# A change to a kernel

A Trainium2 kernel in raw Bass. Each change is traced through the code before it is run; then its result is given, and at the end why.

## The inputs

From the reference program:

~~~python
D_MODEL = 2048
BATCH = 1
SEQ = 256
DEPTH = 1
DEC_BATCH = 8
DEC_SEQ = 8
PAST_LEN = 1024
PAGE_SIZE = 128
HEAD_DIM = 64
RW_WIDTH = D_MODEL // 2
RW_HEADS = RW_WIDTH // HEAD_DIM
AT_WIDTH = D_MODEL - RW_WIDTH
AT_HEADS = AT_WIDTH // HEAD_DIM
MIX_WIDTH = RW_WIDTH + AT_WIDTH
DECAY_LORA = 64
ICLR_LORA = 64
GATE_LORA = 128
GN_EPS = 64e-5
IDX_HEADS = 16
IDX_DIM = 64
TOPK_MAX = 256
Q_BLOCK = 128
N_BUCKETS = 32
MAX_DISTANCE = 128
MEM_TOKENS = 256
X_HEADS = 4
X_HEAD_DIM = 128
X_WIDTH = X_HEADS * X_HEAD_DIM
N_GROUPS = 4
EXPERTS_PER_GROUP = 8
N_EXPERTS = N_GROUPS * EXPERTS_PER_GROUP
TOP_K_EXPERT = 2
D_EXPERT = 512
MOE_BLOCK = 64
NORM_EPS = 1e-6
RW_SPLITS = [RW_WIDTH, 2 * RW_WIDTH, 3 * RW_WIDTH, 3 * RW_WIDTH + DECAY_LORA, 3 * RW_WIDTH + DECAY_LORA + ICLR_LORA]
RW_PROJ = 3 * RW_WIDTH + DECAY_LORA + ICLR_LORA + GATE_LORA
AT_PROJ = 3 * AT_WIDTH + IDX_HEADS * IDX_DIM + IDX_DIM + IDX_HEADS
PROJ_WIDTH = RW_PROJ + AT_PROJ
~~~

The reference program's inputs, by name, type and shape:

~~~text
x_prompt: float32 [1, 256, 2048]
x_sample: float32 [8, 8, 2048]
mem_prompt: float32 [1, 256, 2048]
cache_k: float32 [1, 80, 128, 16, 64]
cache_v: float32 [1, 80, 128, 16, 64]
cache_idx_k: float32 [1, 80, 128, 64]
page_table: int32 [8, 8]
state_wkv: float32 [1, 8, 16, 64, 64]
state_shift: float32 [1, 8, 3328]
cache_mem_k: float32 [1, 8, 256, 4, 128]
cache_mem_v: float32 [1, 8, 256, 4, 128]
g_mix: float32 [1, 2048]
w_in: float32 [1, 2048, 7504]
mu_shift: float32 [1, 3328]
rw_w0: float32 [1, 1024]
rw_w2: float32 [1, 64, 1024]
rw_a0: float32 [1, 1024]
rw_a2: float32 [1, 64, 1024]
rw_g2: float32 [1, 128, 1024]
rw_kk: float32 [1, 1024]
rw_ka: float32 [1, 1024]
rw_rk: float32 [1, 16, 64]
rw_ln_g: float32 [1, 1024]
rw_ln_b: float32 [1, 1024]
w_out: float32 [1, 2048, 2048]
g_cross: float32 [1, 2048]
g_mem: float32 [1, 2048]
w_cq: float32 [1, 2048, 512]
w_ck: float32 [1, 2048, 512]
w_cv: float32 [1, 2048, 512]
w_co: float32 [1, 512, 2048]
g_ffn: float32 [1, 2048]
w_rg: float32 [1, 2048, 4]
b_rg: float32 [1, 4]
w_re: float32 [1, 2048, 32]
b_re: float32 [1, 32]
w_e1: float32 [1, 32, 2048, 512]
w_e3: float32 [1, 32, 2048, 512]
w_e2: float32 [1, 32, 512, 2048]
rel_bias: float32 [32, 16]
g_final: float32 [2048]
~~~

## The kernel

This version passes the check below. Parts that the changes do not touch are left out, as marked.

~~~python
import math
from contextlib import ExitStack
import numpy as np
import concourse.bass as bass
from concourse import mybir
F32 = mybir.dt.float32
I32 = mybir.dt.int32
ALU = mybir.AluOpType
ACT = mybir.ActivationFunctionType
AXX = mybir.AxisListType.X
P = 128
D = 2048
KT = D // P
SP_, SS = 256, 64
TOK = SP_ + SS
DB, T = 8, 8
TILES = [(0, 128), (128, 128), (256, 64)]
HD = 64
NH = 16
HP = NH // 2
RWT = 26
RWP = RWT * P
ATC = 4176
ATT = 33
# ... lines 25 to 31 stand in the diff
XW, XH, MEM = 512, 4, 256
NE, NG, EPG, DE = 32, 4, 8, 512
EPS = 1e-6
SLOTS = 64
RING = 6
GN_EPS = 64e-5
TOPK_P, TOPK_S = 64, 256
REV = 1536
PRM_ORDER = [("mu_shift", 26), ("g_mix", 16), ("rw_w0", 8), ("rw_a0", 8), ("rw_kk", 8), ("rw_ka", 8), ("rw_rk", 8),
             ("rw_ln_g", 8), ("rw_ln_b", 8), ("g_cross", 16), ("PAD", 14), ("g_ffn", 16), ("g_mem", 16)]
PRM = {}
_at = 0
for _n, _k in PRM_ORDER:
    PRM[_n] = (_at, _k)
    _at += _k
PRM_GROUPS = (P - PRM.pop("PAD")[1], _at - P)
def consts():
    p = np.arange(P)
    out = {}
    ident = np.eye(P, dtype=np.float32)
    bones = (p[:, None] // HD == p[None, :] // HD).astype(np.float32)
    def chunk_masks(m, c):
        s, t = np.arange(m)[:, None], np.arange(m)[None, :]
        same = s // c == t // c
        return np.stack([same & (s < t), same & (s <= t)], 1), same & (t < s)
    ab16, lo16 = chunk_masks(64, CP)
    ab8, lo8 = chunk_masks(64, CS)
# ... lines 59 to 69 stand in the diff
        where[n] = (at, a.shape[1])
        at += a.shape[1]
        parts.append(a)
    out["c_main"] = np.ascontiguousarray(np.concatenate(parts, 1))
    to_head = np.stack([2 * j + p[:, None] // HD == np.arange(NH)[None, :] for j in range(HP)], 1)
    out["c_heads"] = np.ascontiguousarray(np.concatenate([to_head.reshape(P, -1), pad(to_head.transpose(2, 1, 0))], 1).astype(np.float32))
    q = np.arange(2 * P)
    cn = np.where(np.arange(SP_)[None, :] <= q[:, None], 0, NEG).reshape(2, P, SP_).transpose(1, 0, 2)
    bq = np.arange(SS)
    cns = np.where((bq[:, None] // T == bq[None, :] // T) & (bq[None, :] % T <= bq[:, None] % T), 0, NEG)
    hq = np.arange(P)
    rep = np.stack([(bq[:, None] // T == b) & (bq[:, None] % T == hq[None, :] % T) for b in range(DB)], 1)
    reph = np.zeros((P, P))
    reph[64:80] = np.arange(NH)[:, None] == hq[None, :] // T
    dqq = hq[:, None] % T == bq[None, :] % T
    at, parts = 0, []
    for n, a in [("cn", cn), ("cns", pad(cns)), ("rep", pad(rep)), ("reph", reph), ("dqq", dqq), ("iota", p[:, None])]:
        a = a.reshape(P, -1).astype(np.float32)
        where[n] = (at, a.shape[1])
        at += a.shape[1]
        parts.append(a)
    out["c_dsa"] = np.ascontiguousarray(np.concatenate(parts, 1))
    at, parts = 0, []
    for n, a in [("ones", np.ones((P, P))), ("upto", p[:, None] <= p[None, :]), ("iota_slots", np.broadcast_to(np.arange(SLOTS), (P, SLOTS)))]:
        a = a.reshape(P, -1).astype(np.float32)
# ... lines 95 to 97 left out
    out["c_moe"] = np.ascontiguousarray(np.concatenate(parts, 1))
    dist = np.maximum(PAST + T - 1 - np.arange(REV), 0)
    far = 16 + (np.log(np.maximum(dist, 1).astype(np.float32) / np.float32(16)) / np.float32(np.log(8.0)) * np.float32(16)).astype(np.int32)
    bucket = np.where(dist < 16, dist, np.minimum(far, 31))
    out["c_bkt"] = (np.arange(32)[:, None] == bucket[None, :]).astype(np.float32)
# ... lines 103 to 108 left out
def view(flat, at, *dims, rows=P):
    letters = "abcdef"[:len(dims)]
    z = flat[0:rows, at:at + math.prod(dims)]
    return z.rearrange(f"p ({' '.join(letters)}) -> p {' '.join(letters)}", **dict(zip(letters[1:], dims[1:]))) if len(dims) > 1 else z
def build(nc, I, O, C):
    st = ExitStack()
    with st:
# ... lines 116 to 121 left out
        cw = lambda n: cm[:, CW[n][0]:CW[n][0] + CW[n][1]]
# ... lines 123 to 126 left out
        xf = x1[:, :, :].rearrange("p t d -> p (t d)")
# ... lines 128 to 133 left out
        with ExitStack() as work_scope:
            work = work_scope.enter_context(nc.sbuf_tensor("work", [P, 16384], F32))
            wf = work[:, :]
            A = {"xf": xf, "wf": wf, "x1": x1, "s_rv": sems.lasting("bias_rows_out"), "s_aop": sems.lasting("prompt_attention_out"),
# ... lines 138 to 140 left out
            with ExitStack() as tmp:
# ... lines 142 to 146 left out
                S.update(vtp=view(xf, 0, 2, AT), aop=view(xf, 2048, HP, SP_), ikw=view(xf, 5632, 3, 80), fa=view(wf, 0, ATT, TOK), ik2=view(wf, 10560, TOK),
                         iqs=view(wf, 10880, DB, HP, 2, T), wts=view(wf, 11904, 576), nm=view(wf, 12480, 2, SP_))
# ... lines 149 to 158 left out
            with ExitStack() as tmp:
                al = lambda n, s, d=F32: tmp.enter_context(nc.sbuf_tensor(n, s, d))
                R = {"t": [al(f"t{i}", [P, HP, TOK])[:, :, :] for i in range(1, 7)] + [al("ar", [P, 2, HP, TOK])], **A}
# ... lines 162 to 213 left out
def norm_to_features(ph, tag, x, sizes, gain, ht, wait_x, tb, scratch, out=None, by_row=False):
    nc, pool_dma_sem, sem, bank, cm, cw, pcol, prm, fr, retire = ph
# ... lines 216 to 228 left out
    def dve(v):
        v.memset(eps, EPS).then_inc(eps_set, 1)
        def scale(t):
# ... lines 232 to 235 left out
            src, dst = x[:m, t, :], out[:m, t, :]
            if by_row:
                src, dst = src.rearrange("m (p k) -> m k p", p=P), dst.rearrange("m (k p) -> m k p", p=P)
            v.tensor_scalar(dst, src, stats[:m, 3, t:t + 1], None, ALU.mult).then_inc(hrm, 1)
        scale(0)
        for t, m in enumerate(sizes):
            for q in range(KT // 4):
# ... lines 243 to 245 left out
                v.tensor_tensor(ht[:, 4 * q:4 * q + 4, 128 * t:128 * t + m],
                                bank[tb[q % 2]][:, 0:4 * m].rearrange("p (a m) -> p a m", a=4),
                                gain[:, 4 * q:4 * q + 4].unsqueeze(2).to_broadcast([P, 4, m]), ALU.mult).then_inc(tpr, 1)
# ... lines 249 to 261 left out
PCH = 256
IQ0, K0, V0, Q0 = 1, 9, 17, 25
FILL_SELECT, FILL_PROMPT, FILL_PROMPT0 = KT * (ATT - K0), 112, 16
class Projection:
    def __init__(self, sems, bank, w, ht, fa, fr, win):
# ... lines 267 to 272 left out
        self.dst = [fa[:80, 32, :]] + [fa[:, i, :] for i in at_tiles[1:]] + [fr[:, i, :] for i in range(RWT)]
        self.width = [80] + [P] * (self.n - 1)
        self.cols = [(RWP + 4096, 80)] + [(RWP + P * i, PCH) for i in at_tiles[1::2]] + [(P * i, PCH) for i in range(0, RWT, 2)]
# ... lines 276 to 278 left out
    def free_chunks(self, tiles):
        last = lambda c: max(n for n in range(self.n) if self.chunk[n] == c)
        return len([c for c in range(len(self.cols)) if c < 2 or last(c - 2) < tiles])
    def load(self, sp, upto):
        while self.sp_at < min(upto, len(self.cols)):
# ... lines 284 to 286 left out
            col, width = self.cols[c]
            sp.dma_start(self.w[:, c % 2, :, 0:width], self.win[:, :, col:col + width]).then_inc(self.s_w[c % 2], 16)
# ... lines 289 to 304 left out
    def take(self, a, upto):
        while self.act_at < min(upto, self.n):
            n = self.act_at
            a.wait_ge(self.made, n + 1)
            a.activation(self.dst[n], self.bank[self.bank_no[n]][:self.width[n], 0:TOK], ACT.Copy).then_inc(self.taken, 1)
            self.act_at += 1
def project(ph, I, C, pj, rev_d, tp_d, bs_d, S):
    nc, pool_dma_sem, sem, bank, cm, cw, pcol, prm, fr, retire = ph
    ht, ss, cd, pti, ki, ci = S["ht"], S["ss"], S["cd"], S["pti"], S["ki"], I["cache_idx_k"][0]
    frf = fr[:, :, :].rearrange("p n c -> p (n c)")
    x = view(S["wf"], 0, 3, D)
# ... lines 316 to 340 left out
    with nc.Block() as block:
        @block.sync
        def _(sp):
# ... lines 344 to 356 left out
            sp.dma_start(pti[:, :], I["page_table"].rearrange("b n -> (b n)").unsqueeze(0)).then_inc(s_pt, 16)
# ... lines 358 to 415 left out
MEMX, MEMW, MEMT = 3200, (7296, 0), 11392
def load_recurrent_constants(sp, I, C, S):
    wf, s_lora = S["wf"], S["s_lora"]
    sp.dma_start(view(wf, LORA["w2a2"], NH * HD, rows=64), I["rw_w2"][0]).then_inc(s_lora, 16)
    sp.dma_start(wf[64:P, LORA["w2a2"]:LORA["w2a2"] + NH * HD], I["rw_a2"][0]).then_inc(s_lora, 16)
    sp.dma_start(view(wf, LORA["heads"], CONSTS["c_heads"].shape[1]), C["c_heads"]).then_inc(s_lora, 16)
    sp.dma_start(view(wf, MEMX, 2, D), I["mem_prompt"][0].rearrange("(t p) d -> p t d", p=P)).then_inc(S["s_memx"], 16)
    sp.dma_start(view(wf, LORA["g2"], NH * HD), I["rw_g2"][0]).then_inc(s_lora, 16)
def load_memory_weights(sp, I, S, c):
    dst = view((S["wf"], S["xf"])[c % 2], MEMW[c % 2], KT, PCH)
    src = I[("w_ck", "w_cv")[c // 2]][0].rearrange("(kt p) n -> p kt n", p=P)[:, :, PCH * (c % 2):PCH * (c % 2) + PCH]
    sp.dma_start(dst, src).then_inc(S["s_wm"][c % 2], 16)
def rwkv_prepare(ph, I, O, C, mkv_d, R):
    nc, pool_dma_sem, sem, bank, cm, cw, pcol, prm, fr, retire = ph
# ... lines 430 to 435 left out
    w2a2, g2, heads = view(wf, LORA["w2a2"], NH * HD), view(wf, LORA["g2"], NH * HD), view(wf, LORA["heads"], CONSTS["c_heads"].shape[1])
    mx, mw, mt = view(wf, MEMX, 2, D), [view((wf, R["xf"])[i], MEMW[i], KT, PCH) for i in range(2)], view(wf, MEMT, KT, MEM)
    mkv = view(R["xf"], 4096, 2, 2, XW)
# ... lines 439 to 451 left out
    bc = lambda name, n=8: pcol(name)[:, 0:n].unsqueeze(2).to_broadcast([P, n, TOK])
    with nc.Block() as block:
# ... lines 454 to 466 left out
        def _(v):
# ... lines 468 to 481 left out
            d(v.tensor_scalar(t1, t1, -float(np.exp(-0.5)), None, ALU.mult))
# ... lines 483 to 487 left out
            for j in range(HP):
                ins = v.tensor_tensor_scan(t3[:, j, :], cw("scan"), t1[:, j, :], 0.0, ALU.mult, ALU.add)
# ... lines 490 to 500 left out
            for src, dst in ((t4, t1), (kk, t2)):
                for a, b, c in ((0, SP_, CP), (SP_, TOK, CS)):
                    n = (b - a) // c
                    cut = lambda z: z[:, :, a:b].rearrange("p h (n c) -> p h n c", c=c)
                    end = t6[:, :, a + c - 1:b:c].unsqueeze(3).to_broadcast([P, HP, n, c])
                    d(v.tensor_tensor(cut(dst), cut(src), end, ALU.mult))
        @block.scalar
        def _(a):
            a.activation(fr[0:64, 24, :], fr[0:64, 24, :], ACT.Tanh).then_inc(squashed, 1)
            a.activation(fr[:, 25, :], fr[:, 25, :], ACT.Sigmoid).then_inc(squashed, 1)
            def take(n, dst, func, bias=0.0):
                a.wait_ge(z_made, n + 1)
                a.activation(dst, bank[n % 4][:, 0:TOK], func, **({} if func == ACT.Copy else {"bias": bias})).then_inc(z_read, 1)
# ... lines 514 to 603 left out
                    lhs, rhs = {"decay": (w2a2[0:64, c], fr[0:64, 24, :]), "iclr": (w2a2[64:P, c], fr[64:P, 24, :]),
                                "bonus": (cw("bones"), t5[:, j, :]),
                                "gate": (g2[:, c], fr[:, 25, :])}[kind]
                    if n >= 4:
                        e.wait_ge(z_read, n - 3)
                    e.matmul(bank[n % 4][:, 0:TOK], lhs, rhs, start=True, stop=True).then_inc(z_made, 1)
                    n += 1
                    memory({"decay": 0, "iclr": 2, "bonus": 1, "gate": 1}[kind])
            memory(KT * 8 - at[0])
def rwkv_core(ph, I, O, ao_d, R):
    nc, pool_dma_sem, sem, bank, cm, cw, pcol, prm, fr, retire = ph
    t1, t2, t3, t4, t5, t6, ar = R["t"]
    yt = t3
    kk, vv = fr[:, 8:16, :], fr[:, 16:24, :]
    with ExitStack() as tmp:
        al = lambda n, s, d=F32: tmp.enter_context(nc.sbuf_tensor(n, s, d))
        sta = al("sta", [P, 4, HD])
        ends = al("ends", [P, HP, SP_ // CP + 8])
    wf, xf = R["wf"], R["xf"]
# ... lines 623 to 629 stand in the diff
    so = t6f[0:HD, 16 * HD:32 * HD].rearrange("p (s a x) -> p s a x", s=2, a=4)
    stb = t6f[:, 32 * HD:36 * HD].rearrange("p (a i) -> p a i", a=4)
    stt = t6f[:, 36 * HD:40 * HD].rearrange("p (a i) -> p a i", a=4)
    ends_ready = sem("ends_ready")
    tm_made, tm_read, ab_made, ab_read = sem("tm_made"), sem("tm_read"), sem("ab_made"), sem("ab_read")
    akv_made, x_begun, xm_made, x_added = sem("akv_made"), sem("x_begun"), sem("xm_made"), sem("x_added")
    sq_made, sq_read, bv_spread, w_spread = sem("sq_made"), sem("sq_read"), sem("bv_spread"), sem("w_spread")
    map_made, map_read, add_read, qy_read = sem("map_made"), sem("map_read"), sem("add_read"), sem("qy_read")
    qy_made, add_made = sem("qy_made"), sem("add_made")
    st_ready, ser_made, y_read, si_turned = sem("state_ready"), sem("step_made"), sem("y_read"), sem("si_turned")
    si_in = [sem("si_in0"), sem("si_in1")]
# ... lines 641 to 652 stand in the diff
    EXPORTS = [(hg, b) for hg in range(2) for b in list(range(DB)) + [None]]
    def quads():
        k = 0
        for gi, (hg, ti) in enumerate(GROUPS):
            t0, m = TILES[ti]
            for q in range(1 if ti == 2 else 2):
                yield k, 2 * gi + q, gi, hg, ti, t0, m, q, 4 * hg + 2 * q
                k += 1
    def taken(buf, f, ti, i):
        if ti == 2:
            return buf[:, f // 2 % 2, 2 * (f % 2) + i, :, :].unsqueeze(2)
        return buf[:, f // 2 % 2, 2 * (f % 2):2 * (f % 2) + 2, E * i:E * i + E, :]
    def counts():
        xs, sq = [0], [0]
        for k, f0, gi, hg, ti, t0, m, q, hp in quads():
            xs.append(xs[-1] + NIT[ti])
            sq.append(sq[-1] + 2 * NIT[ti] - 3)
        return xs, sq
    def places(ti, q, spot):
        return (2 * spot, 2 * spot + 1) if ti == 2 else (8 * q + spot,)
    def parts(gi, place):
        if gi == 0:
            return
        hg, ti = GROUPS[gi - 1]
# ... lines 677 to 684 left out
        elif odd and c % (CP // 16) == CP // 16 - 1:
            yield "step", gi - 1, c // (CP // 16)
# ... lines 687 to 689 left out
    with nc.Block() as block:
# ... lines 691 to 698 left out
                    sp.dma_start(si[:, n % 2, :, :], I["state_wkv"][0, b, 8 * hg:8 * hg + 8].rearrange("h i j -> i h j")).then_inc(si_in[n % 2], 16)
                    n += 1
            nq = len(list(quads()))
            sp.wait_ge(ab_made, 6 * nq)
            sp.dma_start(fr[:, 8:16, :], ao_d).then_inc(R["s_ao"], 16)
            sp.wait_ge(qy_made, nq)
            load_high_rows(sp, I, R, 0)
            retire(sp)
        @block.gpsimd
        def _(g):
            n = [0]
            def send(gi, places):
                for place in places:
                    for part, cg, c in parts(gi, place):
                        if part != "export":
                            continue
                        hg, b = EXPORTS[n[0]]
                        n[0] += 1
                        g.wait_ge(so_read, n[0])
# ... lines 718 to 727 stand in the diff
                            ins = g.tensor_tensor(dst[:, v_, :, :], tms[:, v_, col, :].unsqueeze(1).to_broadcast([P, 8, HD]), em, ALU.mult)
                            if v_ % 2:
# ... lines 730 to 739 stand in the diff
        def _(a):
            ns = 0
            n = [0]
            def chain(gi, place):
                for part, cg, c in parts(gi, place):
                    if part == "export":
                        a.wait_ge(so_turned, n[0] + 1)
                        if n[0] >= 2:
                            a.wait_ge(so_out[n[0] % 2], 16 * (n[0] // 2))
                        a.activation(so[:, n[0] % 2, :, :], bank[CHB][:HD, :].rearrange("i (a x) -> i a x", a=4), ACT.Copy).then_inc(so_read, 1)
                        n[0] += 1
            for k, f0, gi, hg, ti, t0, m, q, hp in quads():
                for p_ in range(2):
                    a.wait_ge(tm_made, 2 * k + p_ + 1)
                    if k:
                        a.wait_ge(qy_made, k)
                    a.activation(tm[:, p_, :, :], bank[p_][:, :].rearrange("t (c x) -> t c x", c=4), ACT.Copy).then_inc(tm_read, 1)
                a.wait_ge(tm_read, 2 * k + 2)
                if ti == 2:
                    a.activation(xx[:, :, 0:HD], tms[:, :, 0, :], ACT.Copy).then_inc(x_begun, 1)
                else:
                    a.activation(xx[:, :, 0:HD], tm[:, :, 0, :].rearrange("t a (p j) -> t a p j", p=2), ACT.Copy).then_inc(x_begun, 1)
                for place in places(ti, q, 0):
                    chain(gi, place)
                a.wait_ge(akv_made, k + 1)
# ... lines 765 to 771 stand in the diff
                        a.wait_ge(sq_made, ns + 1)
# ... lines 773 to 779 stand in the diff
                    a.wait_ge(map_made, f + 1)
                    for i in range(2):
                        ins = a.activation(taken(mts, f, ti, i), bank[MAPB[i]][:, 0:(8 if ti == 2 else 2 * E) * HD].rearrange("p (a b j) -> p a b j", a=(8 if ti == 2 else 2), j=HD), ACT.Copy)
                    ins.then_inc(map_read, 1)
                for place in places(ti, q, 6) + places(ti, q, 7):
                    chain(gi, place)
            for place in range(16):
                chain(NGR, place)
        @block.vector
        def _(v):
            d = chain_of(v, cch)
            n = {"step": 0, "ready": 0, "load": 0, "export": 0}
            v.tensor_copy(ends[:, :, 0:SP_ // CP], t6[:, :, CP - 1:SP_:CP]).then_inc(ends_ready, 1)
            v.tensor_copy(ends[:, :, SP_ // CP:], t6[:, :, SP_ + CS - 1::CS]).then_inc(ends_ready, 1)
            v.wait_ge(ends_ready, 2)
            def chain(gi, place):
                for part, cg, c in parts(gi, place):
                    hg, ti = GROUPS[cg]
                    t0, _ = TILES[ti]
                    C = CP if ti < 2 else CS
# ... lines 800 to 803 left out
                    if part == "load" or (ti == 0 and c == 0):
                        if n["export"]:
                            v.wait_ge(so_turned, n["export"])
                        if part == "load":
                            n["load"] += 1
                            v.wait_ge(si_turned, n["load"])
                            v.tensor_copy(sta[:, :, :], bank[CHB][:, 4 * CP:4 * CP + 4 * HD].rearrange("p (a i) -> p a i", a=4)).then_inc(st_ready, 1)
# ... lines 811 to 816 left out
                    end = ends[:, 4 * hg:4 * hg + 4, t0 // CP + c].unsqueeze(2).to_broadcast([P, 4, HD])
# ... lines 818 to 821 left out
                    dst = sta if ti < 2 else stb
                    if ti == 2 and n["export"]:
                        v.wait_ge(so_turned, n["export"])
                    v.tensor_tensor(dst[:, :, :], stt[:, :, :], bank[CHB][:, 4 * CP:4 * CP + 4 * HD].rearrange("p (a i) -> p a i", a=4), ALU.add).then_inc(st_ready, 1)
# ... lines 826 to 830 left out
            for k, f0, gi, hg, ti, t0, m, q, hp in quads():
                two = cw("ab16" if ti < 2 else "ab8").rearrange("s (a t) -> s a t", a=2)
                low = cw("lo16" if ti < 2 else "lo8")
                for i in range(2 if ti == 2 else 0):
                    v.wait_ge(ab_made, 6 * k + 2 * i + 2)
                    v.tensor_tensor((ab, ak)[i][:, :, :, 0:m], bank[2 + 2 * i][:, :].rearrange("s (h a t) -> s h a t", h=4, a=2),
                                    two.unsqueeze(1).to_broadcast([P, 4, 2, m]), ALU.mult).then_inc(ab_read, 2)
                if ti == 2:
                    v.wait_ge(ab_made, 6 * k + 6)
                    v.tensor_tensor(a1[:, :, 0:m], bank[6][:, 0:4 * m].rearrange("s (h t) -> s h t", h=4),
                                    low.unsqueeze(1).to_broadcast([P, 4, m]), ALU.mult).then_inc(ab_read, 2)
                for i in range(4 if ti < 2 else 0):
                    v.wait_ge(ab_made, 6 * k + i + 1)
                    dst = (ab, ak)[i // 2]
                    v.tensor_tensor(dst[:, i % 2::2, :, 0:SS],
                                    bank[2 + i][:, 0:4 * SS].rearrange("s (h a t) -> s h a t", h=2, a=2),
                                    two.unsqueeze(1).to_broadcast([P, 2, 2, SS]), ALU.mult).then_inc(ab_read, 1)
                for i in range(2 if ti < 2 else 0):
                    v.wait_ge(ab_made, 6 * k + 5 + i)
                    v.tensor_tensor(a1[:, i::2, 0:SS], bank[(6, 1)[i]][:, 0:2 * SS].rearrange("s (h t) -> s h t", h=2),
                                    low.unsqueeze(1).to_broadcast([P, 2, SS]), ALU.mult).then_inc(ab_read, 1)
                for place in places(ti, q, 0):
                    chain(gi, place)
                v.wait_ge(x_begun, 2 * k + 2)
                nit = NIT[ti]
                for it in range(nit):
                    v.wait_ge(xm_made, x_at[k] + it + 1)
                    v.tensor_tensor(xx[:, :, :], xx[:, :, :], bank[it % 2][:, :].rearrange("t (h x) -> t h x", h=4), ALU.add).then_inc(x_added, 1)
                    if it < 4:
                        for place in places(ti, q, it + 1):
                            chain(gi, place)
                    v.wait_ge(x_added, x_at[k] + it + 1)
# ... lines 863 to 874 stand in the diff
                for f in range(f0, f0 + nf):
                    v.wait_ge(add_made, f + 1)
                    for i in range(2):
                        ins = v.tensor_copy(taken(nns, f, ti, i), bank[ADDB[i]][:, 0:(8 if ti == 2 else 2 * E) * HD].rearrange("p (a b j) -> p a b j", a=(8 if ti == 2 else 2), j=HD))
                    ins.then_inc(add_read, 1)
                for place in places(ti, q, 6):
                    chain(gi, place)
                v.wait_ge(qy_made, k + 1)
                if ti == 2:
                    v.tensor_tensor(qys[:, gi % 2, 0, :, 0:m], bank[QYB][:, 0:4 * m].rearrange("p (a t) -> p a t", a=4), ar[:, 1, hp:hp + 4, t0:t0 + m],
                                    ALU.add).then_inc(qy_read, 2)
                    v.tensor_copy(qys[:, gi % 2, 1, :, 0:m], bank[QYB][:, 4 * m:8 * m].rearrange("p (a t) -> p a t", a=4)).then_inc(qy_read, 2)
                for r in range(2 if ti < 2 else 0):
                    part, got = slice(SS * r, SS * r + SS), bank[QYH[r]][:, 0:4 * SS].rearrange("p (b a t) -> p b a t", b=2, a=2)
                    v.tensor_tensor(qys[:, gi % 2, 0, 2 * q:2 * q + 2, part], got[:, 0], ar[:, 1, hp:hp + 2, t0 + SS * r:t0 + SS * r + SS], ALU.add)
                    v.tensor_copy(qys[:, gi % 2, 1, 2 * q:2 * q + 2, part], got[:, 1]).then_inc(qy_read, 1)
                for place in places(ti, q, 7):
                    chain(gi, place)
                v.wait_ge(add_read, f0 + nf)
                v.wait_ge(qy_read, 2 * f0 + 2 * nf)
# ... lines 895 to 897 left out
        def _(e):
            n = {"step": 0, "ready": 0, "load": 0, "export": 0}
            half = lambda z, h: z[HD * (h % 2):HD * (h % 2) + HD]
            def chain(gi, place):
                for part, cg, c in parts(gi, place):
                    hg, ti = GROUPS[cg]
                    C = CP if ti < 2 else CS
# ... lines 905 to 916 left out
                    if part == "load":
                        nb = n["load"]
                        e.wait_ge(si_in[nb % 2], 16 * (nb // 2 + 1))
                        for p_ in range(4):
                            ins = e.transpose(bank[CHB][:, 4 * CP + p_ * HD:4 * CP + (p_ + 1) * HD],
# ... lines 922 to 925 left out
                    elif part == "step":
                        for p_ in range(4):
                            for h in (0, 1):
                                e.matmul(half(bank[CHB][:, 4 * CP + p_ * HD:4 * CP + (p_ + 1) * HD], h), half(mts[:, buf, p_, c, :], h),
                                         half(sta[:, p_, :], h), start=True, stop=True)
                        for p_ in range(4):
                            for h in (0, 1):
                                ins = e.matmul(half(bank[CHB][:, p_ * C:(p_ + 1) * C], h), half(sta[:, p_, :], h),
                                               half(qys[:, buf, 0, p_, C * c:C * (c + 1)], h), start=True, stop=True)
# ... lines 935 to 943 left out
            for k, f0, gi, hg, ti, t0, m, q, hp in quads():
                tok = slice(t0, t0 + m)
                cols = lambda h: slice(HD * (h % 2), HD * (h % 2) + HD)
                for b in range(2):
                    for i, src in enumerate((ar[:, 0], t1, t2, vv)):
                        if ti < 2:
                            ins = e.transpose(bank[b][:, i * P:(i + 1) * P], src[:, hp + b, tok], ident)
                        else:
                            for p_ in (2 * b, 2 * b + 1):
                                for r in (0, 1):
                                    c = HD * (4 * (p_ % 2) + i)
                                    ins = e.matmul(half(bank[b][:, c:c + HD], r), half(src[:, hp + p_, tok], r), half(ident, r)[:, HD * r:HD * r + HD],
                                                   start=True, stop=True)
                    ins.then_inc(tm_made, 1)
                if k:
                    e.wait_ge(map_read, f0)
                    e.wait_ge(add_read, f0)
                    e.wait_ge(qy_read, 2 * f0)
                for i, src in enumerate((t4, kk)):
                    for h in range(4):
                        if ti < 2:
                            for r in (0, 1):
                                ins = e.matmul(half(bank[2 + 2 * i + h % 2][:, (h // 2) * P:(h // 2 + 1) * P], r), half(src[:, hp + h // 2, tok], h)[:, SS * r:SS * r + SS],
                                               half(ar[:, :, hp + h // 2, tok], h)[:, :, SS * r:SS * r + SS], start=True, stop=True)
                            if h >= 2:
                                ins.then_inc(ab_made, 1)
                        else:
                            for r in (0, 1):
                                ins = e.matmul(half(bank[2 + 2 * i][:, 2 * m * h:2 * m * (h + 1)], r), half(src[:, hp + h, tok], r),
                                               half(ar[:, :, hp + h, tok], r), start=True, stop=True)
                    if ti == 2:
                        ins.then_inc(ab_made, 2)
                e.wait_ge(tm_read, 2 * k + 2)
                for h in range(4):
                    if ti < 2:
                        for r in (0, 1):
                            ins = e.matmul(half(bank[(6, 1)[h % 2]][:, (h // 2) * SS:(h // 2 + 1) * SS], r), half(ar[:, 0, hp + h // 2, tok], h)[:, SS * r:SS * r + SS],
                                           half(t4[:, hp + h // 2, tok], h)[:, SS * r:SS * r + SS], start=True, stop=True)
                        if h >= 2:
                            ins.then_inc(ab_made, 1)
                    else:
                        for r in (0, 1):
                            ins = e.matmul(half(bank[6][:, m * h:m * (h + 1)], r), half(ar[:, 0, hp + h, tok], r), half(t4[:, hp + h, tok], r),
# ... lines 987 to 991 left out
                def each(out, lhs, rhs):
                    e.matmul(half(out, 0), half(lhs, 0), half(rhs, 0), start=True, stop=True)
                    return e.matmul(half(out, 1), half(lhs, 1), half(rhs, 1), start=True, stop=True)
                vh = (lambda h: tm[:, h // 2, 3, cols(h)]) if ti < 2 else (lambda h: tms[:, h, 3, :])
# ... lines 996 to 1001 left out
                nit = NIT[ti]
                for it in range(nit):
                    if it:
                        e.wait_ge(x_added, x_at[k] + it)
                        e.wait_ge(sq_read, sq_at[k] + min(2 * it, 2 * nit - 3))
                    up = (lambda h: ab[:, h, 0, 0:SS]) if it == 0 else (lambda h: pw[:, (it - 1) % 2, 0, h, 0:SS])
                    lo = (lambda h: a1[:, h, 0:SS]) if it == 0 else (lambda h: pw[:, (it - 1) % 2, 1, h, 0:SS])
                    for h in range(4):
                        ins = each(bank[it % 2][:, h * P:(h + 1) * P], up(h), xx[:, h, :])
                    ins.then_inc(xm_made, 1)
                    if it < nit - 1:
                        for h in range(4):
                            ins = each(bank[SQB[it][0]][:, h * SS:(h + 1) * SS], lo(h), up(h))
                        ins.then_inc(sq_made, 1)
                    if it < nit - 2:
                        for h in range(4):
                            ins = each(bank[SQB[it][1]][:, h * SS:(h + 1) * SS], up(h), lo(h))
                        ins.then_inc(sq_made, 1)
                    if it < 4:
                        for place in places(ti, q, it + 1):
                            chain(gi, place)
                for spot in range(nit + 1, 5):
# ... lines 1024 to 1047 stand in the diff
                        for p_ in (2 * b, 2 * b + 1):
                            ins = each(bank[MAPB[p_ % 2]][:, :], xx[:, p_, 0:HD], bxs[:, p_, :, :])
                        ins.then_inc(map_made, 1)
                        if b:
                            e.wait_ge(add_read, f0 + 1)
# ... lines 1053 to 1059 stand in the diff
                                    ins = e.matmul(half(bank[ADDB[p_ % 2]][:, :], r), half(tms[:, p_, 1 + i, :], r),
                                                   half((wx, vxs)[i][:, p_, :, :], r), start=(i == 0), stop=(i == 1))
                        ins.then_inc(add_made, 1)
                for place in places(ti, q, 6):
                    chain(gi, place)
                e.wait_ge(map_read, f0 + (2 if ti == 2 else 1))
                for turn in ((0, 1), (2, 3)) if ti < 2 else ((0,), (1,), (2,), (3,)):
                    for i in range(3):
                        for h in turn:
                            lhs, rhs = ((xx[:, h, 0:HD], ab), (xx[:, h, HD:P], ab), (vh(h), ak))[i]
                            if ti < 2:
                                for r in (0, 1):
                                    out = half(bank[QYH[r]][:, (2 * (i > 0) + h // 2) * SS:(2 * (i > 0) + h // 2 + 1) * SS], h)
                                    ins = e.matmul(out, half(lhs, r), half(rhs[:, h, 1, 0:SS], r), start=(i < 2), stop=(i != 1))
                            else:
                                out = bank[QYB][:, (4 * (i > 0) + h) * m:(4 * (i > 0) + h + 1) * m]
                                for r in (0, 1):
                                    ins = e.matmul(half(out, r), half(lhs, r), half(rhs[:, h, 1, 0:m], r), start=(i < 2), stop=(i != 1))
                ins.then_inc(qy_made, 1)
# ... lines 1079 to 1088 left out
def load_high_rows(sp, I, R, c):
    src = I["w_out"][0].rearrange("(kt p) n -> p kt n", p=P)[:, KT // 2:, CH * c:CH * c + CH]
    sp.dma_start(view(R["wf"], 0, 2, KT, CH)[:, 1 - c, KT // 2:, :], src).then_inc(R["s_whigh"][c], 16)
def early_products(e, bank, fr, R, at, count):
    w = view(R["wf"], 0, 2, KT, CH)
# ... lines 1094 to 1109 left out
def rwkv_finish(ph, I, O, C, R):
    nc, pool_dma_sem, sem, bank, cm, cw, pcol, prm, fr, retire = ph
# ... lines 1112 to 1115 left out
    heads = view(t4.rearrange("p a b -> p (a b)"), 0, CONSTS["c_heads"].shape[1])
    w = view(R["wf"], 0, 2, KT, CH)
    hs = HeadSums(heads)
    nr = R["al"]("gnroot", [NH, TOK])
    bc = lambda name: pcol(name)[:, 0:8].unsqueeze(2).to_broadcast([P, 8, TOK])
# ... lines 1121 to 1185 left out
def dsa_select(ph, I, O, pj, rev_d, tp_d, bs_d, S):
    nc, pool_dma_sem, sem, bank, cm, cw, pcol, prm, fr, retire = ph
# ... lines 1188 to 1199 left out
    rl, acc, rln, wsc = view(S["xf"], 4096, 2, SP_), view(S["xf"], 4608, 2, SP_), view(S["xf"], 5120, DB, SS), view(S["xf"], 5872, 2, NH)
    sc, turns = view(S["wf"], 12992, KEYS, rows=SS), view(S["wf"], 14080, 2, KEYS)
# ... lines 1202 to 1212 left out
    cols = KEY_COLS[0:2]
    spread_q = lambda b: iqs[:, b, :, :, :].rearrange("p h a q -> p (h a q)")
    tail = K0 + 3 + 4
    with nc.Block() as block:
# ... lines 1217 to 1241 left out
        def _(g):
            for b in range(DB):
                if b >= 2:
                    g.wait_ge(kit_made, 2 * (b - 1))
                g.tensor_copy(kd[:, b % 2, :, :, :], ki[:, b, :, :].unsqueeze(2).to_broadcast([P, NPG, 2, HD])).then_inc(kd_done, 1)
# ... lines 1247 to 1308 left out
        def _(a):
# ... lines 1310 to 1329 left out
            for b in range(DB):
                for i, (c0, c1) in enumerate(cols):
# ... lines 1332 to 1339 left out
            for g, (t, t0, m, c, kind, o) in enumerate(groups):
                a.wait_ge(kt_made, g + 1)
                if kind == "k":
                    if t == 2 and o == 0:
                        a.wait_ge(s_kv[0], 48)
                    dst = ktok[:m, t % 2, o * P:o * P + 512]
                else:
                    dst = vtp[:, t, o * P:o * P + 512] if t < 2 else vts[:, o * P:o * P + 512]
                a.activation(dst, bank[g % 2][:m, :], ACT.Copy).then_inc(kt_read, 1)
# ... lines 1349 to 1351 left out
        def _(v):
# ... lines 1353 to 1378 left out
            for qt in range(2):
# ... lines 1380 to 1385 left out
                top_mask(v, d, scp, m8, turns[:, 0, 0:nk], turns[:, 1, 0:nk], cum[:, 0:nk], one[:, 0:1].to_broadcast([P, nk]), need, TOPK_P, nm[:, qt, 0:nk], P)
# ... lines 1387 to 1390 left out
            for i, (c0, c1) in enumerate(cols):
# ... lines 1392 to 1395 left out
            top_mask(v, d, sc[:, :], m8, turns[0:SS, 0, :], turns[0:SS, 1, :], cum[0:SS, :], one[0:SS, 0:1].to_broadcast([SS, KEYS]), need, TOPK_S, nms[:, :], SS)
# ... lines 1397 to 1416 left out
def dsa_prompt(ph, I, O, pj, tp_d, ao_d, S):
    nc, pool_dma_sem, sem, bank, cm, cw, pcol, prm, fr, retire = ph
# ... lines 1419 to 1422 left out
    bp, lg, pt = view(S["wf"], 12992, 2, 2, SP_), view(S["wf"], 14016, 2, 2, SP_), view(S["wf"], 15040, 2, 4, P)
    s_bp = [sem("bias_in0"), sem("bias_in1")]
    bm_done, qk_made, lg_done, mx_done, ex_done, rc_done = [sem("p_" + n) for n in ("bm", "qk", "logits", "max", "exp", "recip")]
    nrm, pt_made, pt_read, o_made, o_read, qkn_done = [sem("p_" + n) for n in ("norm", "turned", "taken", "o", "o_read", "sample_qk_kept")]
    units = [(qt, hp) for qt in range(2) for hp in range(HP)]
    fill = (FILL_PROMPT - FILL_PROMPT0) // len(units) // 2
    def normalize(g, n):
        nk = P * (units[n][0] + 1)
        g.wait_ge(rc_done, n + 1)
        g.tensor_tensor(lg[:, n % 2, :, 0:nk], lg[:, n % 2, :, 0:nk], sm[:, 2, n % 2, :].unsqueeze(2).to_broadcast([P, 2, nk]), ALU.mult).then_inc(nrm, 1)
# ... lines 1433 to 1439 left out
    with nc.Block() as block:
# ... lines 1441 to 1455 left out
        def _(g):
            for n, (qt, hp) in enumerate(units):
                nk = P * (qt + 1)
                g.wait_ge(s_bp[n % 2], 16 * (n // 2 + 1))
                g.tensor_tensor(bp[:, n % 2, :, 0:nk], bp[:, n % 2, :, 0:nk], nm[:, qt, 0:nk].unsqueeze(1).to_broadcast([P, 2, nk]), ALU.add).then_inc(bm_done, 1)
# ... lines 1461 to 1526 left out
def load_page(sp, I, pti, dst, src, i):
    page = sp.value_load(pti[0:1, i:i + 1], min_val=0, max_val=I["cache_k"].shape[1] - 1)
    return sp.dma_start(dst, src[bass.DynSlice(page, 1), :, :].squeeze(0))
KEY_COLS = [(0, 512), (512, 1024), (1024, KEYS)]
def sample_attention(ph, I, O, C, pj, bs_d, ao_d, S):
    nc, pool_dma_sem, sem, bank, cm, cw, pcol, prm, fr, retire = ph
# ... lines 1533 to 1540 left out
    vp, kp, ktr = view(S["xf"], 0, VPN, AT), view(wf, 0, NPG, AT), view(wf, 8192, HP, 512)
    pt, bs, lg, om = view(wf, 12288, 9, P), view(wf, 13440, KEYS), view(wf, 14528, KEYS), view(wf, 15616, 2 * P)
    sho, lgn = view(wf, 15872, 9, RWT), view(wf, 16128, SS)
# ... lines 1544 to 1552 left out
    cols = KEY_COLS[0:2]
# ... lines 1554 to 1567 left out
    with nc.Block() as block:
        @block.sync
        def _(sp):
# ... lines 1571 to 1591 left out
            dst = O["shift_s"][0].rearrange("b (c p) -> (b c) p", p=P)
            for g in range(2):
                sp.dma_start(dst[104 * g:104 * g + 104, :], shw[:, 1 + g, :]).then_inc(s_sho, 16)
# ... lines 1595 to 1728 left out
        def _(v):
# ... lines 1730 to 1739 left out
            def shift(g):
# ... lines 1741 to 1749 left out
                d(v.tensor_tensor(dd, dd, pcol("mu_shift")[:, c0:c0 + n].unsqueeze(2).to_broadcast([P, n, TOK]), ALU.mult))
# ... lines 1751 to 1757 left out
            for b in range(DB):
                if b:
                    v.wait_ge(pt_made, 3 * b)
                for i, (c0, c1) in enumerate(cols):
# ... lines 1762 to 1777 left out
def mix_out(ph, I, O, mkv_d, S):
    nc, pool_dma_sem, sem, bank, cm, cw, pcol, prm, fr, retire = ph
# ... lines 1780 to 1786 left out
    w = view(S["wf"], 0, 2, KT, CH)
# ... lines 1788 to 1794 left out
    with nc.Block() as block:
        @block.sync
        def _(sp):
            for i, dst in enumerate((mk, mv)):
                sp.dma_start(dst[:, :, :], mkv_d[i]).then_inc(s_mkv, 16)
# ... lines 1800 to 1807 left out
            sp.dma_start(view(S["wf"], 0, XH, D), I["w_co"][0].rearrange("(h p) n -> p h n", p=P)).then_inc(S["s_wco"], 16)
# ... lines 1809 to 1826 left out
        def _(v):
            v.memset(eps, EPS).then_inc(n_eps, 1)
            v.wait_ge(S["s_x1"], 48)
            def keep(t):
                m = TILES[t][1]
                for q in range(KT // 4):
                    v.wait_ge(n_turned, 4 * t + q + 1)
                    v.tensor_tensor(ht[:, 4 * q:4 * q + 4, P * t:P * t + m], bank[4 + q % 3][:, 0:4 * m].rearrange("p (a m) -> p a m", a=4),
                                    pcol("g_cross")[:, 4 * q:4 * q + 4].unsqueeze(2).to_broadcast([P, 4, m]), ALU.mult).then_inc(n_kept, 1)
# ... lines 1836 to 1904 left out
def cross(ph, I, O, S):
    nc, pool_dma_sem, sem, bank, cm, cw, pcol, prm, fr, retire = ph
    x1, mk, mv, mkt, qt_, ckk = S["x1"], S["mk"], S["mv"], S["mkt"], S["qt"], S["ckk"]
    cvv, wco = view(S["wf"], 8192, 4, 2, XW), view(S["wf"], 0, XH, D)
# ... lines 1909 to 1927 left out
    with nc.Block() as block:
# ... lines 1929 to 2057 left out
        def _(v):
# ... lines 2059 to 2062 left out
            def softmax(n):
# ... lines 2064 to 2078 left out
                v.tensor_tensor(lg[:, n, 0:w, :], lg[:, n, 0:w, :], sm[:, n, 2, 0:w].unsqueeze(2).to_broadcast([P, w, MEM]), ALU.mult).then_inc(nrm, 1)
# ... lines 2080 to 2093 left out
def route(ph, I, S):
    nc, pool_dma_sem, sem, bank, cm, cw, pcol, prm, fr, retire = ph
# ... lines 2096 to 2124 left out
    with nc.Block() as block:
# ... lines 2126 to 2165 left out
        def _(v):
# ... lines 2167 to 2175 left out
            b3 = lambda z, n: z.unsqueeze(2).to_broadcast([P, 3, n])
# ... lines 2177 to 2183 left out
            d(v.tensor_tensor(el.rearrange("p t (g x) -> p t g x", g=NG), el.rearrange("p t (g x) -> p t g x", g=NG),
                              eg[:, :, :].unsqueeze(3).to_broadcast([P, 3, NG, EPG]), ALU.add))
# ... lines 2186 to 2189 left out
            v.tensor_tensor(ex[:, :, :], el, m8[:, :, 0:1].to_broadcast([P, 3, NE]), ALU.subtract).then_inc(subs, 1)
# ... lines 2191 to 2210 left out
def load_expert_unit(sp, I, S, p, u, ahead=0):
    w, s_w = S["w"], S["s_w"]
    for a_ in range(2):
# ... lines 2214 to 2218 left out
        if u < 8:
# ... lines 2220 to 2222 left out
            dst = w[:, u % RING, a_, :].rearrange("p (k n) -> p k n", k=4)
        else:
# ... lines 2225 to 2227 left out
            dst = w[:, u % RING, a_, :]
        sp.dma_start(dst, src).then_inc(s_w[u % RING], 16)
def experts(ph, I, S):
    nc, pool_dma_sem, sem, bank, cm, cw, pcol, prm, fr, retire = ph
# ... lines 2232 to 2245 left out
    half = lambda z, a: z[SLOTS * a:SLOTS * a + SLOTS]
# ... lines 2247 to 2254 left out
    with nc.Block() as block:
# ... lines 2256 to 2285 left out
        def _(v):
            mine = lambda z, q: z[:, :, bass.DynSlice(4 * q, 4)].unsqueeze(3).to_broadcast([P, 3, 4, SLOTS])
            cut = lambda z: z.rearrange("p t (e s) -> p t e s", e=4)
            def onehots(r, q):
                v.tensor_tensor(cut(oh), cmw(cmo, "iota_slots").unsqueeze(1).unsqueeze(1).to_broadcast([P, 3, 4, SLOTS]), mine(slot, q), ALU.is_equal).then_inc(oh_ready, 1)
                v.wait_ge(oh_ready, r * QUADS + (q + 1))
            def take_rows(r, q, buf, h):
                for i in range(4):
                    v.wait_ge(xg_made, (r * QUADS + q) * 8 + (4 * h + i + 1))
                    k = first_k(h, i)
                    v.tensor_tensor(xg[buf][:, k:k + 3:2, :], bank[GB[i // 2][i % 2]][:, :].rearrange("p (k s) -> p k s", k=2),
                                    S["gx"][:, k:k + 3:2].unsqueeze(2).to_broadcast([P, 2, QS]), ALU.mult).then_inc(xg_read, 1)
# ... lines 2298 to 2351 left out
        def _(e):
            def gather(r, q, h):
                e.wait_ge(oh_ready, r * QUADS + (q + 1))
                for j in range(2):
                    for y in range(2):
# ... lines 2357 to 2360 left out
                        for i in range(2):
                            k = 8 * h + 4 * j + 2 * y + i
                            ins = e.matmul(bank[GB[j][i]][:, QS * y:QS * y + QS], half(hn[:, 2, k * P:(k + 1) * P], i), half(oh[:, 2, :], i),
# ... lines 2364 to 2370 left out
            def hidden(g, buf, h, units):
                for u in units:
                    e.wait_ge(s_w[u % RING], 64 * g + 32 * (u // RING + 1))
                    for k in range(4):
                        for a_ in range(2):
                            kk = 4 * (u % 4) + k
                            ins = e.matmul(half(bank[u // 4], a_), xg[buf][:, kk, P * h + SLOTS * a_:P * h + SLOTS * a_ + SLOTS],
                                           w[:, u % RING, a_, DE * k:DE * k + DE], start=(kk == 0), stop=(kk == KT - 1))
                    ins.then_inc(w_used, 1)
            def scatter(g):
                e.wait_ge(sg_read, g + 1)
                e.wait_ge(y_read, 4 * g + 4)
                for i, (t, t0, c) in enumerate(OUTS):
# ... lines 2384 to 2388 left out
                    else:
                        for a_ in range(2):
                            ins = e.matmul(half(b, a_), sg[:, t0:t0 + SS], ys[:, CH * (c + 2 * a_):CH * (c + 2 * a_) + CH], start=True, stop=True)
                    ins.then_inc(sc_made, 1)
            def step(r, q, buf, first, last):
                for h in range(2):
# ... lines 2395 to 2420 left out
                    for f in range(4):
                        u = 8 + f
                        e.wait_ge(s_w[u % RING], 64 * g + 32 * (u // RING + 1))
                        for c in range(4):
                            if f == 0 and c == 2 and not last:
                                e.wait_ge(xg_read, (r * QUADS + q) * 8 + (8 + 4 * h + 4))
                            for a_ in range(2):
                                ins = e.matmul(half(bank[2 + c], a_), ut[:, f, SLOTS * a_:SLOTS * a_ + SLOTS],
# ... lines 2429 to 2437 left out
    nc, pool_dma_sem, sem, bank, cm, cw, pcol, prm, fr, retire = ph
# ... lines 2439 to 2517 left out
~~~

## The check

Each version is built for the chip and then run in the instruction-level simulator with its race detector on. The run must end, and the outputs must be finite and agree with the reference within bounds. A version can fail by a data race, a semaphore race, a deadlock, NaN or inf, wrong values, a read of memory that it has not written, or a refusal by the build. The simulator fills memory that was never written with NaN and refuses most reads of bytes that still belong to an earlier tile.

## Change 1, to the kernel above

~~~diff
--- before.py
+++ after.py
@@ -25,7 +25,7 @@
 AT = NH * HD
 IDXW = NH ** -0.5 * HD ** -0.5
 CH = 512
-CP, CS = 32, 8
+CP, CS = 64, 8
 PAST, PAGE, NPG = 1024, 128, 8
 KEYS = PAST + SS
 NEG = -1.0e30
@@ -59,11 +59,10 @@
     scan = np.ones(TOK)
     scan[0:SP_:CP] = 0
     scan[SP_::CS] = 0
-    em2 = p[:, None] // CP % 2 == np.arange(2)[None, :]
     em8 = p[:, None] % SS // CS == np.arange(8)[None, :]
     pad = lambda a: np.concatenate([a.reshape(a.shape[0], -1), np.zeros((P - a.shape[0], a[0].size))], 0)
     cols = [("ident", ident), ("bones", bones), ("ab16", np.tile(ab16, (2, 1, 1))), ("lo16", np.tile(lo16, (2, 1))), ("ab8", np.tile(ab8, (2, 1, 1))), ("lo8", np.tile(lo8, (2, 1))),
-            ("scan", np.broadcast_to(scan, (P, TOK))), ("em2", em2), ("em8", em8)]
+            ("scan", np.broadcast_to(scan, (P, TOK))), ("em8", em8)]
     where, at, parts = {}, 0, []
     for n, a in cols:
         a = a.reshape(P, -1).astype(np.float32)
@@ -623,7 +622,7 @@
     mts, nns, qys = view(wf, 0, 2, 4, 8, HD), view(wf, 4096, 2, 4, 8, HD), view(wf, 8192, 2, 2, 4, P)
     tm, ab, ak, a1 = view(wf, 10240, 2, 4, P), view(wf, 11264, 4, 2, P), view(wf, 12288, 4, 2, P), view(wf, 13312, 4, P)
     pw, xx = view(wf, 13824, 2, 2, 4, P), view(wf, 15872, 4, P)
-    bx, vx, wx = view(xf, 0, 2, 8, P), view(xf, 2048, 2, 8, P), view(xf, 4096, 4, 8, HD)
+    wx = view(xf, 4096, 4, 8, HD)
     tms, bxs, vxs = view(wf, 10240, 4, 4, HD), view(xf, 0, 4, 8, HD), view(xf, 2048, 4, 8, HD)
     t6f = t6.rearrange("p a b -> p (a b)")
     si = t6f[0:HD, 0:16 * HD].rearrange("p (s h j) -> p s h j", s=2, h=8)
@@ -641,12 +640,12 @@
     so_turned, so_read = sem("so_turned"), sem("so_read")
     so_out = R["s_so"]
     cch = sem("core_dve_chain")
-    NIT = (5, 5, 3)
+    NIT = (6, 6, 3)
     E = HD // CP
     MAPB, ADDB = (2, 3), (4, 5)
     QYB, CHB = 6, 7
     QYH = (6, 2)
-    SQB = [(2, 3), (4, 5), (2, 3), (4, 5)]
+    SQB = [(2, 3), (4, 5), (2, 3), (4, 5), (2, 3)]
     ident = cw("ident")
     GROUPS = [(hg, ti) for hg in range(2) for ti in (2, 0, 1)]
     NGR = len(GROUPS)
@@ -718,10 +717,10 @@
                         dst = (O["wkv_p"][0, 0] if b is None else O["wkv_s"][0, b])[8 * hg:8 * hg + 8]
                         g.dma_start(dst.rearrange("h i j -> i h j"), so[:, (n[0] - 1) % 2, :, :].rearrange("i a (p j) -> i (a p) j", p=2)).then_inc(so_out[(n[0] - 1) % 2], 16)
             for k, f0, gi, hg, ti, t0, m, q, hp in quads():
-                g.wait_ge(tm_read, 2 * k + 2)
-                if k:
-                    g.wait_ge(add_made, f0)
                 if ti == 2:
+                    g.wait_ge(tm_read, 2 * k + 2)
+                    if k:
+                        g.wait_ge(add_made, f0)
                     em = cw("em8").unsqueeze(2).to_broadcast([P, 8, HD])
                     for dst, col in ((bxs, 1), (vxs, 3)):
                         for v_ in range(4):
@@ -730,10 +729,6 @@
                                 ins.then_inc(bv_spread, 1)
                     send(gi, range(16))
                     continue
-                em = cw("em2").unsqueeze(2).to_broadcast([P, E, P])
-                for dst, col in ((bx, 1), (vx, 3)):
-                    for p_ in range(2):
-                        g.tensor_tensor(dst[:, p_, 0:E, :], tm[:, p_, col, :].unsqueeze(1).to_broadcast([P, E, P]), em, ALU.mult).then_inc(bv_spread, 1)
                 send(gi, range(8 * q, 8 * q + 8))
             send(NGR, range(16))
         @block.scalar
@@ -765,7 +760,7 @@
                 a.activation(xx[:, :, HD:P], bank[0][:, 0:4 * HD].rearrange("t (h j) -> t h j", h=4), ACT.Copy).then_inc(x_begun, 1)
                 nit = NIT[ti]
                 for it in range(nit - 1):
-                    if it < 3:
+                    if it < 4:
                         for place in places(ti, q, it + 1):
                             chain(gi, place)
                     for half in range(2 if it < nit - 2 else 1):
@@ -773,7 +768,7 @@
                         a.activation(pw[:, it % 2, half, :, 0:SS], bank[SQB[it][half]][:, 0:4 * SS].rearrange("t (h s) -> t h s", h=4),
                                      ACT.Copy).then_inc(sq_read, 1)
                         ns += 1
-                for spot in range(min(nit, 4), 6):
+                for spot in range(min(nit, 5), 6):
                     for place in places(ti, q, spot):
                         chain(gi, place)
                 for f in range(f0, f0 + (2 if ti == 2 else 1)):
@@ -863,12 +858,11 @@
                 for spot in range(nit + 1, 5):
                     for place in places(ti, q, spot):
                         chain(gi, place)
-                ne = E if ti < 2 else 8
-                em = cw("em2" if ti < 2 else "em8").unsqueeze(2).to_broadcast([P, ne, HD])
                 if k == 0:
                     v.wait_ge(R["s_mkv"], 96)
-                for h in range(4):
-                    v.tensor_tensor(wx[:, h, 0:ne, :], xx[:, h, HD:P].unsqueeze(1).to_broadcast([P, ne, HD]), em, ALU.mult).then_inc(w_spread, 1)
+                em = cw("em8").unsqueeze(2).to_broadcast([P, 8, HD])
+                for h in range(4 if ti == 2 else 0):
+                    v.tensor_tensor(wx[:, h, :, :], xx[:, h, HD:P].unsqueeze(1).to_broadcast([P, 8, HD]), em, ALU.mult).then_inc(w_spread, 1)
                 for place in places(ti, q, 5):
                     chain(gi, place)
                 nf = 2 if ti == 2 else 1
@@ -1024,24 +1018,23 @@
                     for place in places(ti, q, spot):
                         chain(gi, place)
                 e.wait_ge(x_added, x_at[k + 1])
-                e.wait_ge(bv_spread, 4 * k + 4)
                 if ti < 2:
                     for p_ in range(2):
                         for h in (2 * p_, 2 * p_ + 1):
                             for r in (0, 1):
                                 ins = e.matmul(half(bank[MAPB[r]][:, E * HD * p_:E * HD * (p_ + 1)], h), half(xx[:, h, 0:HD], r),
-                                               half(bx[:, p_, 0:E, cols(h)], r), start=True, stop=True)
+                                               half(tm[:, p_, 1, cols(h)], r), start=True, stop=True)
                     ins.then_inc(map_made, 1)
                     chain(gi, 8 * q + 5)
-                    e.wait_ge(w_spread, 4 * k + 4)
                     for p_ in range(2):
                         for i in range(2):
                             for h in (2 * p_, 2 * p_ + 1):
                                 for r in (0, 1):
                                     ins = e.matmul(half(bank[ADDB[r]][:, E * HD * p_:E * HD * (p_ + 1)], h), half(tm[:, p_, 1 + i, cols(h)], r),
-                                                   half((wx[:, h, 0:E, :], vx[:, p_, 0:E, cols(h)])[i], r), start=(i == 0), stop=(i == 1))
+                                                   half((xx[:, h, HD:P], tm[:, p_, 3, cols(h)])[i], r), start=(i == 0), stop=(i == 1))
                     ins.then_inc(add_made, 1)
                 else:
+                    e.wait_ge(bv_spread, 4 * (gi // 3 + 1))
                     for b in range(2):
                         if b:
                             e.wait_ge(map_read, f0 + 1)
@@ -1053,7 +1046,7 @@
                         else:
                             for place in places(ti, q, 5):
                                 chain(gi, place)
-                            e.wait_ge(w_spread, 4 * k + 4)
+                            e.wait_ge(w_spread, 4 * (gi // 3 + 1))
                         for p_ in (2 * b, 2 * b + 1):
                             for i in range(2):
                                 for r in (0, 1):
~~~

### Trace

1. The hunks in order.
 - CP goes from 32 to 64.
 - Column block `em2` leaves `c_main`.
 - `bx` and `vx` go; `wx` stays at xf 4096.
 - NIT becomes (6, 6, 3), and SQB gains a fifth pair (2, 3).
 - GpSimd: the `tm_read`/`add_made` waits move under `ti == 2`, and the prompt spread is removed.
 - ACT: `it < 4` and `min(nit, 5)`.
 - DVE: `wx` is written only for ti 2.
 - PE: prompt map and add read `tm` and `xx` directly, and the `bv_spread`/`w_spread` thresholds become `4 * (gi // 3 + 1)`.

2. Constants. `chunk_masks(64, CP)` now has one chunk of 64, so the strict mask has nilpotency 64. Factors I + A^(2^i) for i = 0..5 cover powers up to 63, which needs six iterations, and NIT is 6. `scan` is zero at 0, 64, 128, 192. In the preparation, n = 256/64 = 4 and the end slice `t6[:, :, 63:256:64]` has 4 entries. `ends` has 4+8 = 12 columns; indices are t0//64 + c = 0, 1 for tile 0, then 2, 3 for tile 1, then 4 + c for samples. The copy `ends[:, :, 4:]` takes 8. These agree.

3. Does the longer chunk overflow? Log decay per step is at least -exp(-0.5) = -0.607, so a chunk sums to about -38.8. The inverse factor is about 7e16, inside fp32. Masked entries are finite times zero. Kept entries are products whose exponents cancel to at most 1; cumulative rounding near 39 costs a few 1e-6 relative. Nothing becomes inf or NaN here.

4. E = 64//64 = 1. Map output is `bank[MAPB[r]][:, 64*p_ : 64*(p_+1)]`, with rhs `half(tm[:, p_, 1, cols(h)], r)` of 64 partitions by 64 columns, so the shapes match. ACT reads 2·E·HD = 128 columns as (2, 1, 64), and `taken` gives a slice `E*i:E*i+1` of the same shape. The step reads `mts[:, buf, p_, c, :]` for c in 0, 1, which are the two slots i = r. Each token half is now one whole chunk, so the old mask would be all ones on that half; dropping it changes no sum.

5. Bank 7: the step writes Y at `p_*C`, ending at 4·64 = 256, and state at `4*CP + p_*HD`, ending at 256+256 = 512 fp32, which is 2048 bytes. This exactly fills one bank. The Trainium skill's PSUM page puts one bank at 512 fp32, so it is legal. Load transposes and the DVE readers use the same `4 * CP`.

6. Step schedule: `c % (CP // 16) == CP // 16 - 1` with CP//16 = 4 fires at c = 3 and 7, yielding steps 0 and 1. The printed ending requires `odd`; the definitions of `c` and `odd` are left out, but the printed division gives chunk numbers fitting two chunks per tile. Printed DVE and PE bodies index by that chunk.

7. Squares. PE for nit 6: it = 0..4 issues the first half, it = 0..3 the second, nine in all; `counts` gives 2·6-3 = 9. ACT loops it in range(5), two halves for it < 4, then one: also nine. PE waits `sq_at + min(2*it, 9)`: it = 1 waits 2, it = 3 waits 6, it = 5 waits 9. At it = 4 bank 2 is rewritten; its it = 2 contents were copied by count 6, already awaited. Is bank 2 still being read when map writes it? The wait for 9 at it = 5 precedes map, so all ACT reads are finished. Banks 4 and 5 for add close by the same wait.

8. `pw` has two slots. ACT writes slot 0 at it = 4 after `sq_made` of it = 4. PE last read slot 0 at it = 3, earlier in order; the skill's TensorE page says matmuls complete in program order. PE at it = 5 uses slot (5-1)%2 = 0 after count 9. Only half 0 is written at it = 4, and only `up` is read at it = 5, so the missing `lo` is never touched.

9. Chain places on three engines. ACT: spot 0, then 1..4 inside it = 0..3, spot 5 from range(5, 6), then 6 and 7. DVE and PE: 0, then 1..4 through `if it < 4`; range(7, 5) is empty; then 5, 6, 7. Samples, nit 3: ACT takes 1, 2 then range(3, 6), complete. Can ACT block at place 4 before copying it = 3's square? Of ACT's square copies, PE's matmuls of it = 3 and its place 4 need only `sq_read` through it = 2, which ACT has done; DVE adds it = 3 then chains. No cycle shows in the printed lines.

10. Spread counts. The ti 2 spread increments `bv_spread` on odd v_ for two dsts: 4 per sample group. Sample groups are gi = 0 and 3, with thresholds 4 and 8. `w_spread` increments per h: 4 then 8. Prompt quads contribute none, so the totals are exact, from a single engine each.

11. What did the removed waits order besides the spread? PE's map and add now read `xx` after `e.wait_ge(x_added, x_at[k + 1])`, the last DVE write. `tm` was awaited by `tm_read, 2 * k + 2` earlier in the quad. Overwriting: ACT rewrites `tm` and `xx` in the next quad after `a.wait_ge(qy_made, k)`, and QY matmuls follow add on PE, so both reads are done. Operands share partition half r, and each output half h has its own quadrants.

12. Add accumulation in bank 4+r: p_ = 0, i = 0 starts h = 0 and 1 on separate partition halves, then i = 1 adds; p_ = 1 begins only after that. A start clears bits in its quadrants, but the earlier group there is complete. Sums survive.

13. GpSimd at gi = 3, k = 5: f0 = 6, waiting `tm_read` 12 and `add_made` 6. Each group gives 2 to `add_made`, so gi 0..2 are finished and `bxs`/`vxs` are free. On prompt quads it now only sends, gated by `so_read`. DVE's `wx` at gi = 3 follows its own `add_read` wait of every earlier quad; `s_mkv` still precedes the first write at xf 4096.

14. Removing `em2` shrinks `c_main` by two columns; printed consumers go by `cw` name, and no printed line still names `em2`, `bx` or `vx`. How the left-out lines load `cm` is not shown.

15. Weighing: no fault was found. The riskiest new access is the prompt add reading `xx[:, h, HD:P]` and `tm` with no spread wait; `x_added` before it and `qy_made` ahead of the rewrite close it. The remaining risk lies in left-out chain lines and in numerical tolerance at chunk 64. The forecast is a pass.

Verdict before the run: it passes the check (chance of passing: 84 in 100).

### Result

The version passed the check.

## Why change 1 passed

A near version deadlocked:

~~~text
DeadlockException: Deadlock detected!
simulate(): machine quiescent with 10 timeline(s) still parked — deadlock:
  Core 0: PE waits for ACT, ACT waits for PE.
  The program has branches, so an instruction said to be still to come may never run.
  Core 0: PE is stuck at I-10066 (EventSemaphore, just before kernel.py:915): so_read (Sem136) is 1 and must be >= 2. ACT I-8711 (Activation, kernel.py:744) would add 1, but comes 1 instruction after I-8709, where ACT is stuck; 16 more instructions would add to it.
[cut]
~~~

From that version to this one:

~~~diff
--- before.py
+++ after.py
@@ -761,5 +761,5 @@
                 nit = NIT[ti]
                 for it in range(nit - 1):
-                    if it < 3:
+                    if it < 4:
                         for place in places(ti, q, it + 1):
                             chain(gi, place)
@@ -769,5 +769,5 @@
                                      ACT.Copy).then_inc(sq_read, 1)
                         ns += 1
-                for spot in range(min(nit, 4), 6):
+                for spot in range(min(nit, 5), 6):
                     for place in places(ti, q, spot):
                         chain(gi, place)
~~~

A place easily broken is the per-quad order of the state-chain work on PE and ACT, because NIT grows from 5 to 6 for prompt tiles. PE runs place `it + 1` after the products of iteration `it`, under `if it < 4`, so place 4 falls after it = 3 and before PE issues the square of it = 4. ACT does its export copy `.then_inc(so_read, 1)` inside the same places, so it must reach place 4 before it waits for that square.

ACT's `if it < 4` puts place 4 at the head of it = 3, and `range(min(nit, 5), 6)` leaves only place 5 to that loop. The near version kept `it < 3` and `range(min(nit, 4), 6)`, so ACT reached place 4 only after the copies of it = 3 and it = 4.

The message fits: PE is stuck with so_read at 1, needing 2, and ACT's export copy I-8711 comes after I-8709, where ACT is stuck. I-8709 is likely the stage awaiting it = 4's `sq_made`, which PE issues only after place 4. The deciding rule comes from the code: two in-order queues that wait on each other must take shared places in compatible order.

On a chip. No chip run of this version is shown, and a pass in the simulator leaves that open.

The trace in hindsight. The forecast was right. Step 9 decided it: it listed the places on each engine and asked whether ACT could block at place 4.

Step 4 is false in "the old mask would be all ones on that half". With CP = 64, `p[:, None] // CP % 2` makes column 0 of em2 one for p below 64 and zero for 64 to 127, and column 1 the reverse. Reading `tm` directly is still right.

Steps 6, 9 and 14 rested partly on left-out lines: the bounds of `c`, the chain bodies, the loading of `cm`. The pass settles the tolerance doubt at chunk 64, and the chain doubt for the simulator. Step 15 named the prompt add as riskiest; the near version's run shows that ACT's place order could break the change too.

To carry over. When an iteration count changes in a loop that interleaves a second semaphore chain, list for each engine the iteration before which every place runs, and check that no engine holds a place behind work its partner issues only after that place.
